# A change to a kernel

A Trainium2 kernel in raw Bass. Each change is traced through the code before it is run; then its result is given, and at the end why.

## The inputs

From the reference program:

~~~python
D_MODEL = 1024
BATCH = 1
SEQ = 256
DEPTH = 2
N_MIXERS = 2
N_EVEN = (DEPTH + 1) // 2
N_ODD = DEPTH // 2
NORM_EPS = 1e-6
RWKV_HEAD_DIM = 64
RWKV_HEADS = D_MODEL // RWKV_HEAD_DIM
LORA_DECAY = 64
LORA_AAA = 64
LORA_MV = 32
LORA_GATE = 160
LNX_EPS = 64e-5
N_SHIFT_MIX = 6
S5_GROUP = 16
S5_GROUPS = D_MODEL // S5_GROUP
S5_STATE = 64
S5_DT_MIN = 1e-3
S5_DT_MAX = 1e-1
S5_EIG_MAX = -1e-4
D_FF = 2816
N_EXPERTS = 8
TOP_K = 2
D_EXPERT = 3584
MOE_BLOCK = 256
kernel_name = 'rwkv7_s5_moe_hybrid'
~~~

The reference program's inputs, by name, type and shape:

~~~text
x: float32 [1, 256, 1024]
norm_mix: float32 [2, 1024]
norm_ffn: float32 [2, 1024]
final_norm: float32 [1024]
rwkv_mu: float32 [1, 6, 1024]
rwkv_w_rkv: float32 [1, 3, 1024, 1024]
rwkv_w0: float32 [1, 1024]
rwkv_w1: float32 [1, 1024, 64]
rwkv_w2: float32 [1, 64, 1024]
rwkv_a0: float32 [1, 1024]
rwkv_a1: float32 [1, 1024, 64]
rwkv_a2: float32 [1, 64, 1024]
rwkv_g1: float32 [1, 1024, 160]
rwkv_g2: float32 [1, 160, 1024]
rwkv_k_k: float32 [1, 1024]
rwkv_k_a: float32 [1, 1024]
rwkv_r_k: float32 [1, 16, 64]
rwkv_lnx_w: float32 [1, 1024]
rwkv_lnx_b: float32 [1, 1024]
rwkv_w_o: float32 [1, 1024, 1024]
rwkv_v0: float32 [0, 1024]
rwkv_v1: float32 [0, 1024, 32]
rwkv_v2: float32 [0, 32, 1024]
s5_lam_re: float32 [1, 64, 64]
s5_lam_im: float32 [1, 64, 64]
s5_log_step: float32 [1, 64]
s5_b_re: float32 [1, 64, 64, 16]
s5_b_im: float32 [1, 64, 64, 16]
s5_c_re: float32 [1, 64, 16, 64]
s5_c_im: float32 [1, 64, 16, 64]
s5_d: float32 [1, 1024]
s5_w_glu: float32 [1, 1024, 2048]
s5_b_glu: float32 [1, 2048]
ffn_gate: float32 [1, 1024, 2816]
ffn_up: float32 [1, 1024, 2816]
ffn_down: float32 [1, 2816, 1024]
moe_router: float32 [1, 1024, 8]
moe_gate: float32 [1, 8, 1024, 3584]
moe_up: float32 [1, 8, 1024, 3584]
moe_down: float32 [1, 8, 3584, 1024]
~~~

## The kernel

This version passes the check below. Parts that the changes do not touch are left out, as marked.

~~~python
from contextlib import ExitStack
import math
import numpy as np
import concourse.bass as bass
from concourse import mybir
F32 = mybir.dt.float32
I32 = mybir.dt.int32
U32 = mybir.dt.uint32
ALU = mybir.AluOpType
ACT = mybir.ActivationFunctionType
F32R = mybir.dt.float32r
AX_X = mybir.AxisListType.X
P = 128
D = 1024
T = 256
KC = D // P
HEADS, HD = 16, 64
FF, FE, NEXP = 2816, 3584, 8
STATES = 64
CH = 64
# ... lines 21 to 26 left out
NGLU = 8
NRING = 4
# ... lines 29 to 32 left out
NQ = 4
# ... lines 34 to 40 stand in the diff
          "k_k", "k_a", "r_k", "ln_w", "ln_b", "s5_d", "glu_a", "glu_b"]
C_ID, C_ONE, C_HEAD, C_M2, C_EYE, C_LVL = 0, 128, 256, 384, 512, 576
C_CUM = C_LVL + LEVELS * CH
C_IOTA = C_CUM + 128
C_TOK = C_IOTA + 128
C_E8 = C_TOK + 256
C_RST = C_E8 + 8
C_HSEL = C_RST + 512
C_SPR = C_HSEL + 64
C_END = C_SPR + 256
# ... lines 51 to 73 left out
def build(nc, xT, prm_d, con_d, wsq, wffn, wglu, wmoe, lora1_d, lora2_d, s5p_d, s5b_d, s5c_d, rout_d, out_d):
    with ExitStack() as ctx:
        base = 16512
        usable = 229368
        def at(name, shape, dt, off_kb=None, off=None):
            o = base + (int(off_kb * 1024) if off is None else off)
            n = int(np.prod(shape[1:])) * 4
            assert o + n <= usable, (name, o, n)
            return nc.alloc_sbuf_tensor_at(name, shape, dt, offset=o)
        names = {}
        def S(name):
            if name not in names:
                names[name] = ctx.enter_context(nc.semaphore(name))
            return names[name]
        RING = at("RING", [P, NRING, NARROW], F32, 0)
        RLO = at("RLO", [P, NRING, NARROW], F32R, 0)
        RHI = at("RHI", [P, 2, NARROW], F32R, 32)
# ... lines 91 to 96 left out
        CON = at("CON", [P, C_END], F32, 80)
# ... lines 98 to 133 left out
        AR = at("AR", [P, KC, 2, 2, 2, CH], F32, r(64))
        WC = at("WC", [P, KC, 4], F32, off=r(116) * 1024)
# ... lines 136 to 155 left out
        WOH = [at(f"WOH{n}", [P, NARROW], F32R, o) for n, o in enumerate((48, r(104)))]
# ... lines 157 to 163 left out
        BK = [CW[:, STEP], CW[:, 0], BK2[:, :, :, :]]
# ... lines 165 to 186 left out
        S5P = at("S5P", [P, 3, 32], F32, r(112))
# ... lines 188 to 218 stand in the diff
        head_ones = CON[:, C_HEAD:C_HEAD + P]
        def prm(name, j=None):
            o = PARAMS.index(name) * KC
            if j is None:
                return PRM[:, o:o + KC].unsqueeze(2).to_broadcast([P, KC, T])
# ... lines 224 to 226 left out
        def flat(ap):
            return ap.rearrange("p a b -> p (a b)")
        def item(n):
            return RING[:, n % NRING, :], S(f"f_in{n % NRING}"), 16 * (n // NRING + 1)
        def glu_in(t):
            if t < NRING:
# ... lines 233 to 246 stand in the diff
        RG_AT = (None, 0, 2, 1)
        G_BANK = (5, 6, 7, 3)
        W_BANK = (6, 0, 1, 2)
        SUM_BANK = (7, 7, 3, 0, 4)
        SPREAD_BANK = {0: 3, 1: 3, 2: 4, 4: 0}
# ... lines 252 to 255 left out
        def spread_scale(n, chunks):
            first = SPREAD_BANK[n]
            return PS[:, first:first + 4, 0:QT].unsqueeze(1).to_broadcast([P, chunks, 4, QT])
        halves = (slice(0, KC // 2), slice(KC // 2, KC))
        block = ctx.enter_context(nc.Block())
        def chain(eng, name):
            count = [0]
            def link(ins):
                count[0] += 1
                ins.then_inc(S(name), 1)
                eng.wait_ge(S(name), count[0])
            return link
        @block.sync
        def _(sp):
# ... lines 270 to 281 left out
            for n in range(NRING, NSQ):
                sp.wait_ge(S("used"), n - NRING + 1)
                load(n, wsq[ORDER[n]])
            for t in range(NFFN):
                if t < 2:
                    sp.wait_ge(S("used"), 13 + t)
                else:
                    sp.wait_ge(S("f_alo"), 2 * (t - 1))
                sp.dma_start(FRA[:, t % 2, :], wffn[t][:, 0:NARROW]).then_inc(S(f"fa_in{t % 2}"), 16)
                if t < 2:
                    sp.wait_ge(S("used"), 15)
                else:
                    sp.wait_ge(S("f_blo"), t - 1)
                sp.dma_start(FRB[:, t % 2, :], wffn[t][:, NARROW:WIDE]).then_inc(S(f"fb_in{t % 2}"), 16)
            sp.wait_ge(S("used"), NSQ + NFFN)
            for t in range(NGLU):
# ... lines 298 to 327 stand in the diff
                pair = slice(2 * g, 2 * g + 2)
                sp.wait_ge(S("n_out"), 24 + 2 * (g + 1))
                sp.dma_start(out_d[:, pair, :], HN[:, pair, :]).then_inc(S("out_sent"), 16)
            sp.wait_ge(S("out_sent"), 16 * NG)
        @block.scalar
        def _(act):
            def square(n, sq, chunks):
                act.activation(flat(sq[:, chunks, :]), flat(HT[:, chunks, :]), ACT.Square).then_inc(S("sq"), 1)
# ... lines 336 to 341 stand in the diff
                act.wait_ge(S(f"x_in{n}"), 16)
                square(0, XX, h)
            act.wait_ge(S("const_in"), 16)
            for j in range(KC):
                if j == KC // 2:
                    root(0)
                act.activation(HNP[:, j, 1:T + 1], HT[:, j, :], ACT.Copy, scale=prm("mix0", j)).then_inc(S("x_gain"), 1)
# ... lines 349 to 545 left out
            for t in range(NFFN):
# ... lines 547 to 552 left out
                act.activation(FHH[:, t % 2, :], FHF[:, t % 2, :], ACT.Copy).then_inc(S("f_hh"), 1)
# ... lines 554 to 564 left out
            root(2)
# ... lines 566 to 588 stand in the diff
            act.wait_ge(S("t_rstd"), 1)
            for b in range(2):
                act.wait_ge(S("xt_ps"), b + 1)
                act.activation(XTOK[:, b, :], flat(PS[:, 1 + 3 * b:3 + 3 * b, :]), ACT.Copy, scale=RT[:, b, 13, 0:1])\
# ... lines 593 to 649 stand in the diff
            root(4)
        @block.tensor
        def _(pe):
            def norm_part(n, sq, part, start, stop, per=1):
                pe.wait_ge(S("sq"), (0, 2, 6, 10, 17)[n] + part + 1)
                one = ONE0[:, :] if n == 0 else ones
                for k in range(part * per, part * per + per):
                    for q in range(4):
                        mm = pe.matmul(PS[32 * q:32 * q + 32, SUM_BANK[n], 0:QT], one[:, 0:32], sq[:, k, q * QT:(q + 1) * QT],
# ... lines 659 to 1107 left out
            for g in range(NG):
# ... lines 1109 to 1115 stand in the diff
                    if part == 0 or cc == 0:
                        pe.wait_ge(S("n_out"), 16 + (c + 1 if part == 0 else KC))
                    for m in range(2):
                        for i in range(STEP):
                            for q in range(NQ):
                                first = m * T + cc * CHUNKS
                                mm = pe.matmul(PS[:, 4 * part + q, first:first + CHUNKS], BBT[STEP - 1 - i][strip(q), m, c, :],
                                               by_step(HN[strip(q), c, :])[:, :, i], start=i == 0, stop=i == STEP - 1,
                                               tile_position=(32 * q, 0), skip_group_check=True)
                                if cc == 3 and m == 1 and i == STEP - 1:
                                    mm.then_inc(S("bu_ps"), 1)
            def taps(part):
                for c in range(4 * part, 4 * part + 4):
                    pe.wait_ge(S("s_lin"), c // 2 + 1)
                    for d in range(STEP):
                        for q in range(NQ):
                            out = by_step(PS[strip(q), c // 2, c % 2 * T:(c % 2 + 1) * T])
                            pe.matmul(out[:, :, d:STEP], TAP[c // 4][strip(q), c % 4, d, :],
                                      by_step(HN[strip(q), c, :])[:, :, 0:STEP - d], start=c % 2 == 0 and d == 0, stop=False,
                                      tile_position=(32 * q, 32 * q), skip_group_check=True)
# ... lines 1136 to 1196 left out
            def turn_tokens(b, chunks):
                for k in chunks:
                    tr = pe.transpose(PS[:, 1 + 3 * b + k // 4, k % 4 * P:(k % 4 + 1) * P], HG[:, k, b * P:(b + 1) * P], ident)
# ... lines 1200 to 1202 left out
            route_part(NGLU - 1).then_inc(S("logits"), 1)
            square_part(NGLU - 1).then_inc(S("n_sum"), 1)
# ... lines 1205 to 1207 left out
            cum, m0, m1 = CON[:, C_CUM:C_CUM + P], RT[:, 0, 5, 0:8], RT[:, 1, 5, 0:8]
            pe.matmul(PS[:, 7, 0:16].rearrange("p (b e) -> p b e", b=2), cum, RT[:, :, 5, 0:8], start=True, stop=True,
                      skip_group_check=True)
# ... lines 1211 to 1266 stand in the diff
                    out = half(5 + n // 2 % 2, n % 2)
                    pe.matmul(out, OH[:, n * P:(n + 1) * P], SELT[:, :], start=True, stop=False)
# ... lines 1269 to 1291 stand in the diff
            pe.wait_ge(S("xt_sb"), 2)
            gather(0)
            pe.wait_ge(S("pos"), 1)
            block(0, True, False)
# ... lines 1296 to 1314 stand in the diff
                    mm = pe.matmul(out, OL[:, n * P:(n + 1) * P], SELT[:, :], start=False, stop=True)
                mm.then_inc(S("scat_ps"), 1)
            norm(4, SQE)
        @block.vector
        def _(dve):
            link = chain(dve, "dve_chain")
            tt, ts, stt = dve.tensor_tensor, dve.tensor_scalar, dve.scalar_tensor_tensor
            banks0, banks4 = flat(PS[:, 0:4, :]), flat(PS[:, 4:8, :])
            def scale_of_tokens(n):
                dve.wait_ge(S("n_sum"), SUMMED[n])
                ts(NT[:, 0:QT], PS[:, SUM_BANK[n], 0:QT], 1.0 / D, NORM_EPS, ALU.mult, ALU.add).then_inc(S("n_var"), 1)
# ... lines 1326 to 1704 left out
            for n in range(2 * NQ):
                if n < 2 * NQ - 1:
                    turn_by(n + 1)
# ... lines 1708 to 1723 stand in the diff
                dve.wait_ge(S("g_mul"), t + 1)
# ... lines 1725 to 1740 stand in the diff
                link(dve.max(RT[:, b, 1, 0:8], RT[:, b, 0, 0:8]))
            dve.wait_ge(S("n_sum"), SUMMED[3])
            ts(both(12, 1), PS[:, 3, 0:2].rearrange("p (b e) -> p b e", b=2), 1.0 / D, NORM_EPS, ALU.mult, ALU.add)\
# ... lines 1744 to 1757 left out
            link(stt(POS[:, :, 0:8], PS[:, 7, 0:16].rearrange("p (b e) -> p b e", b=2), 1.0, both(5), ALU.add, ALU.mult))
            def slots(col):
                for n in range(2):
                    ts(SEL[:, n, :], iota1, POS[:, n, bass.ds(col, 1)], None, ALU.is_equal).then_inc(S("sel"), 1)
# ... lines 1762 to 1771 stand in the diff
            link(tt(both(9, 1), both(8, 1), both(7, 1), ALU.mult))
# ... lines 1773 to 1867 stand in the diff
# ... lines 1868 to 1874 left out
        def _(pool):
# ... lines 1876 to 1904 left out
            for n in range(2 * NQ):
# ... lines 1906 to 1909 left out
                for x, trig in ((SPC, COS), (SPS, SIN)):
                    tt(x[:, :, :], SGS[:, v, :, :], trig[:, n:n + 1, :].to_broadcast([P, 2, T]), ALU.mult).then_inc(S("s_prod"), 1)
# ... lines 1912 to 1914 left out
                tt(PQ[:, q, 0, :], SPC[:, 0, :], SPS[:, 1, :], ALU.subtract).then_inc(S("s_prod"), 1)
# ... lines 1916 to 1922 stand in the diff
                tt(HN[:, h, :], HT[:, h, :], of_half, ALU.mult).then_inc(S("end_g"), 1)
def kernel(**inputs):
# ... lines 1925 to 1927 left out
    col = lambda v: v.reshape(KC, P).T
# ... lines 1929 to 1973 left out
~~~

## The check

Each version is built for the chip and then run in the instruction-level simulator with its race detector on. The run must end, and the outputs must be finite and agree with the reference within bounds. A version can fail by a data race, a semaphore race, a deadlock, NaN or inf, wrong values, a read of memory that it has not written, or a refusal by the build. The simulator fills memory that was never written with NaN and refuses most reads of bytes that still belong to an earlier tile.

## Change 1, to the kernel above

~~~diff
--- before.py
+++ after.py
@@ -34,7 +34,13 @@
 CHUNKS = T // STEP
 FM = FE // P
 NP = FM // 2
-PAIR_SLOT = (0, 1, 2, 3, 0, 1, 2, 0, 1, 2, 0, 1, 2, 3)
+SLOTS = 96
+STRIPS = SLOTS // 32
+GROUPS = FM * STRIPS // 4
+RA, RB = 7, 7
+LAG = 3
+MORE = 5
+GU_BANK = (0, 1, 4)
 WIDE, NARROW = 3 * D, 2 * D
 LEVELS = 6
 PARAMS = ["mix0", "mix1", "ffn0", "ffn1", "final", "mu0", "mu1", "mu2", "mu3", "mu4", "mu5", "w0", "a0",
@@ -188,31 +194,27 @@
         S5T = at("S5T", [P, 21, 32], F32, off=r(112) * 1024 + 384)
         DD = at("DD", [P, KC, 32], F32, off=r(115) * 1024 + 512)
         E32 = at("E32", [P, 32], F32, off=r(115) * 1024 + 384)
-        EXA = [at(f"EXA{n}", [P, 2, NARROW], F32, o) for n, o in enumerate((r(0), r(16), r(32), 0))]
-        EXB = [at(f"EXB{n}", [P, 2, D], F32, o) for n, o in enumerate((r(48), r(100), 16, r(64)))]
-        LOA = [at(f"LOA{n}", [P, 2, NARROW], F32R, o) for n, o in enumerate((r(0), r(16), r(32), 0))]
-        LOB = [at(f"LOB{n}", [P, 2, D], F32R, o) for n, o in enumerate((r(48), r(100), 16, r(64)))]
-        WH = at("WH", [P, 4, WIDE], F32R, 24)
-        SEL = at("SEL", [P, 2, P], F32, r(60))
-        SELT = at("SELT", [P, T], F32R, r(61))
-        MSG = at("MSG", [P, 2, P], F32, r(62))
-        MHF = at("MHF", [P, 2, P], F32, r(63))
-        XTOK = at("XTOK", [P, 2, D], F32, r(72))
-        XGH = at("XGH", [P, KC, P], F32R, r(80))
-        XGL = at("XGL", [P, KC, P], F32R, r(84))
-        MHH = at("MHH", [P, 2, P], F32R, r(88))
-        MHL = at("MHL", [P, 2, P], F32R, r(89))
-        OH = at("OH", [P, D], F32R, r(92))
-        OL = at("OL", [P, D], F32R, r(96))
-        SQE = at("SQE", [P, KC, T], F32, r(100))
+        EXA = [at(f"EXA{n}", [P, 2, NARROW], F32, o) for n, o in enumerate((r(0), r(16), r(32), 0, 16, 32, 48))]
+        EXB = [at(f"EXB{n}", [P, D], F32, o) for n, o in enumerate((r(48), r(52), r(72), r(76), r(96), r(100), 64))]
+        SEL = at("SEL", [P, 2, SLOTS], F32, r(70))
+        SELT = at("SELT", [SLOTS, T], F32R, r(71))
+        MSG = at("MSG", [P, P], F32, r(104))
+        MHF = at("MHF", [P, P], F32, off=r(104) * 1024 + 512)
+        MHT = at("MHT", [P, FM // 7 * SLOTS], F32, r(105))
+        XTOK = at("XTOK", [P, 2, D], F32, r(56))
+        XGT = at("XGT", [P, KC, SLOTS], F32, r(64))
+        OH = at("OH", [SLOTS, D], F32R, r(80))
+        OL = at("OL", [SLOTS, D], F32R, r(84))
+        OQ = at("OQ", [SLOTS, D // 4], F32, r(88))
+        SQE = at("SQE", [P, KC, T], F32, r(0))
         HG = at("HG", [P, KC, T], F32, r(80))
         RT = at("RT", [P, 2, 16, 16], F32, r(109))
-        POS = at("POS", [P, 2, 16], F32, r(111))
-        GAT = at("GAT", [P, 2, 16], F32, off=r(111) * 1024 + 128)
-        GSL = at("GSL", [P, 1], F32, off=r(111) * 1024 + 256)
-        GCOL = at("GCOL", [P, 2, 1], F32, off=r(111) * 1024 + 384)
-        META = at("META", [1, 24], I32, off=r(111) * 1024 + 416)
-        OV = at("OV", [P, 16, 8], F32, off=r(111) * 1024 + 512)
+        POS = at("POS", [P, 2, 24], F32, r(111))
+        GAT = at("GAT", [P, 2, 24], F32, off=r(111) * 1024 + 192)
+        GSL = at("GSL", [SLOTS, 1], F32, off=r(111) * 1024 + 384)
+        GCOL = at("GCOL", [P, 2, 1], F32, off=r(111) * 1024 + 416)
+        META = at("META", [1, 28], I32, off=r(111) * 1024 + 448)
+        OV = at("OV", [P, 14, 8], F32, off=r(111) * 1024 + 576)
         IDX = at("IDX", [P, 2, 8], U32, r(112))
         PS = ctx.enter_context(nc.psum_tensor("PS", [P, 8, 512], F32))
         ident, ones = CON[:, C_ID:C_ID + P], CON[:, C_ONE:C_ONE + P]
@@ -233,14 +235,16 @@
                 return S(f"f_in{t}"), 16 * (len(range(t, NSQ, NRING)) + 1)
             part = "ab"[(t - NRING) // 2]
             return S(f"f{part}_in{t % 2}"), 16 * (NFFN // 2 + 1)
-        def expert_in(part, b, n):
-            slot = PAIR_SLOT[n // 2]
-            turn = PAIR_SLOT[:n // 2].count(slot) + 1
-            return S(f"m{part}_in{slot}"), (b * PAIR_SLOT.count(slot) + turn) * 16
-        def slot_before(p):
-            return max(x for x in range(p - NP, p) if PAIR_SLOT[x % NP] == PAIR_SLOT[p])
-        def after(b, p):
-            return (b, p) if p < NP else (b + 1, p - NP)
+        def rows_in(b, p):
+            return S(f"ma_in{p % RA}"), (b * (NP // RA) + p // RA + 1) * 16
+        def down_in(b, i):
+            of_ring, turn = i % RB, (b * (FM // RB) + i // RB + 1) * 16
+            if of_ring < NRING:
+                return S(f"f_in{of_ring}"), turn + glu_in(of_ring)[1]
+            return S(f"mb_in{of_ring}"), turn
+        def pair_done(b, p):
+            return b * GROUPS + 3 * (p // 2) + 2 + p % 2
+        strip = lambda q: slice(32 * q, 32 * q + 32)
         ROUNDS = {4: (0, 0), 5: (0, 2), 6: (None, 0), 8: (1, 0), 9: (1, 2), 10: (2, 0), 11: (2, 2), 12: (3, 0), 13: (3, 2)}
         TURNED = (0, 6, 10, 14)
         Y_BANK = (4, 0, 1, 2)
@@ -298,30 +302,33 @@
                 sp.dma_start(GLUW[:, t, :], wglu[t]).then_inc(glu_in(t)[0], 16)
             def load_a(b, p, ex):
                 two = wmoe[bass.ds(ex * FM + 2 * p, 2)].rearrange("e p c -> p e c")
-                sp.dma_start(EXA[PAIR_SLOT[p]][:, :, :], two[:, :, 0:NARROW]).then_inc(expert_in("a", b, 2 * p)[0], 16)
-            def load_b(b, p, ex):
-                two = wmoe[bass.ds(ex * FM + 2 * p, 2)].rearrange("e p c -> p e c")
-                sp.dma_start(EXB[PAIR_SLOT[p]][:, :, :], two[:, :, NARROW:WIDE]).then_inc(expert_in("b", b, 2 * p)[0], 16)
+                sp.dma_start(EXA[p % RA][:, :, :], two[:, :, 0:NARROW]).then_inc(rows_in(b, p)[0], 16)
+            def load_b(b, i, ex):
+                one = wmoe[bass.ds(ex * FM + i, 1)].rearrange("e p c -> p (e c)")
+                sp.dma_start(EXB[i % RB][:, :], one[:, NARROW:WIDE]).then_inc(down_in(b, i)[0], 16)
             def load_block(b, ex, first=False):
-                for p in range(NP + 1):
+                for p in range(NP + LAG):
                     if p < NP:
-                        if not first or slot_before(p) >= 0:
-                            sp.wait_ge(S("m_ps2"), b * NP + slot_before(p) + 1)
-                        elif p == 3:
-                            sp.wait_ge(S("glu_used"), 2)
+                        if p >= RA:
+                            sp.wait_ge(S("m_gu"), pair_done(b, p - RA))
+                        elif not first:
+                            sp.wait_ge(S("m_gu"), pair_done(b - 1, p - RA + NP))
+                        elif p >= 3:
+                            sp.wait_ge(S("glu_used"), 2 * (p - 3) + 1)
                         load_a(b, p, ex)
-                    if p > 0:
-                        if not first or slot_before(p - 1) >= 0:
-                            sp.wait_ge(S("m_used"), b * NP + slot_before(p - 1) + 1)
-                        elif p == 4:
-                            sp.wait_ge(S("glu_used"), NGLU)
-                        load_b(b, p - 1, ex)
+                    if p >= LAG:
+                        for i in (2 * (p - LAG), 2 * (p - LAG) + 1):
+                            if not first or i >= RB:
+                                sp.wait_ge(S("m_used"), b * FM + i - RB + 1)
+                            elif i == RB - 1:
+                                sp.wait_ge(S("glu_used"), NGLU)
+                            load_b(b, i, ex)
             sp.wait_ge(S("yq_ps"), KC)
             load_block(0, 0, True)
             for b in range(1, NEXP - 1):
                 load_block(b, b)
             sp.wait_ge(S("meta"), 1)
-            last_block = sp.value_load(META[0:1, 0:1], min_val=NEXP - 1, max_val=NEXP + 2)
+            last_block = sp.value_load(META[0:1, 0:1], min_val=NEXP - 1, max_val=NEXP - 1 + MORE)
             with sp.Fori(NEXP - 1, last_block + 1) as b:
                 load_block(b, sp.value_load(META[0:1, bass.ds(b + 1, 1)], min_val=0, max_val=NEXP - 1))
             for g in range(NG):
@@ -336,6 +343,7 @@
             def root(n):
                 act.wait_ge(S("n_var"), SUMMED[n])
                 act.activation(NT[:, 0:QT], NT[:, 0:QT], ACT.Sqrt).then_inc(S("n_std"), 1)
+            act.sem_inc(S("o_hi"), 1)
             act.wait_ge(S("padded"), 1)
             act.activation(NT[:, 0:1], ONE0[:, 0:1], ACT.Sqrt)
             for n, h in enumerate(halves):
@@ -566,23 +574,12 @@
             for c in range(0, KC, 2):
                 act.wait_ge(S("yq_ps"), c + 2)
                 act.activation(flat(HN[:, c:c + 2, :]), PS[:, c // 2, :], ACT.Gelu_apprx_tanh).then_inc(S("s_y"), 1)
-            def hi_a(b, n):
-                act.wait_ge(*expert_in("a", b, n))
-                act.activation(WH[:, n % 4, 0:NARROW], EXA[PAIR_SLOT[n // 2]][:, n % 2, :], ACT.Copy).then_inc(S("m_ahi"), 1)
-            def hi_b(b, n):
-                act.wait_ge(*expert_in("b", b, n))
-                act.activation(WH[:, n % 4, NARROW:WIDE], EXB[PAIR_SLOT[n // 2]][:, n % 2, :], ACT.Copy).then_inc(S("m_bhi"), 1)
             for t in range(NGLU):
                 act.wait_ge(S("glu_used"), t + 1)
                 act.activation(GSG[:, t % 4, :], half(4 + t % 4, 1), ACT.Sigmoid, bias=prm("glu_b", t)).then_inc(S("g_sig"), 1)
                 if t < NGLU - 1:
                     act.wait_ge(S("h_out"), 8 + t + 1)
                     square(3, SQG, slice(t, t + 1))
-                if t in (4, 5):
-                    hi_a(0, t - 4)
-                    hi_b(0, t - 4)
-                elif t == 6:
-                    hi_a(0, 2)
             act.activation(RT[:, 0, 14, 0:1], ones[:, 0:1], ACT.Sqrt)
             act.wait_ge(S("n_var"), SUMMED[3])
             act.activation(RT[:, :, 12, 0:1], RT[:, :, 12, 0:1], ACT.Sqrt).then_inc(S("n_std"), 1)
@@ -593,57 +590,51 @@
                    .then_inc(S("xt_sb"), 1)
             act.wait_ge(S("mask"), 2)
             act.activation(RT[:, :, 7, 0:1], RT[:, :, 6, 0:1], ACT.Exp).then_inc(S("gate_exp"), 1)
+            def gate(b, g):
+                act.wait_ge(S("m_gu"), b * GROUPS + g + 1)
+                if g > 0 or not isinstance(b, int) or b > 0:
+                    act.wait_ge(S("m_mul"), b * GROUPS + g)
+                act.activation(MSG[:, :], PS[:, GU_BANK[g % 3], 0:P], ACT.Silu).then_inc(S("m_silu"), 1)
             def gathered(b):
-                act.wait_ge(S("xg_ps"), b + 2)
-                act.activation(flat(XGH[:, :, :]), flat(PS[:, 5:7, :]), ACT.Copy).then_inc(S("xg_hi"), 1)
-            def gate(b, p):
-                act.wait_ge(S("m_ps2"), b * NP + p + 1)
-                act.activation(MSG[:, :, :], PS[:, p % 2, :].rearrange("p (e t) -> p e t", e=2)[:, :, 0:P], ACT.Silu)\
-                   .then_inc(S("m_silu"), 1)
-            def turned(b, p):
-                act.wait_ge(S("ht_ps"), b * NP + p + 1)
-                act.activation(flat(MHH[:, :, :]), PS[:, 4, 0:2 * P], ACT.Copy).then_inc(S("m_hh"), 1)
-            def step(b, p, first, last):
-                fresh = first and p == 0
-                gate(b, p)
-                if p == NP - 1 and not last:
-                    gathered(b + 1)
-                if p + 2 < NP or not last:
-                    hi_a(*after(b, p + 2)[:1], 2 * after(b, p + 2)[1])
-                if p == 0 and not first:
-                    act.wait_ge(S("m_used"), b * NP)
-                    act.activation(OH[:, :], flat(PS[:, 2:4, :]), ACT.Copy, scale=GSL[:, 0:1]).then_inc(S("o_hi"), 1)
-                if p + 2 < NP or not last:
-                    hi_a(after(b, p + 2)[0], 2 * after(b, p + 2)[1] + 1)
-                turned(b, p)
-                if p + 1 < NP or not last:
-                    if not fresh:
-                        act.wait_ge(S("m_used"), b * NP + p)
-                    for e in range(2):
-                        hi_b(after(b, p + 1)[0], 2 * after(b, p + 1)[1] + e)
-                if p == 3:
-                    act.wait_ge(S("selt_ps"), b + 1)
-                    act.activation(SELT[:, :], PS[:, 7, 0:T], ACT.Copy).then_inc(S("selt"), 1)
+                act.wait_ge(S("xg_ps"), b + 1)
+                act.activation(flat(XGT[:, halves[1], :]), PS[:, 6, 0:4 * SLOTS], ACT.Copy).then_inc(S("xg_act"), 1)
+            def turned(b, g):
+                act.wait_ge(S("ht_ps"), b * GROUPS + g + 1)
+                act.activation(MHT[:, g % 3 * P:(g % 3 + 1) * P], PS[:, 7, 384:512], ACT.Copy).then_inc(S("m_ht"), 1)
+            def out_high(blocks):
+                act.wait_ge(S("m_used"), blocks * FM)
+                act.activation(OH[:, 0:768], flat(PS[:, 2:4, :])[0:SLOTS, 0:768], ACT.Copy, scale=GSL[:, 0:1]).then_inc(S("o_hi"), 1)
+                act.wait_ge(S("o_q"), blocks * STRIPS)
+                act.activation(OH[:, 768:D], OQ[:, :], ACT.Copy, scale=GSL[:, 0:1]).then_inc(S("o_hi"), 1)
             def steps(b, first, last):
-                for p in range(NP):
-                    step(b, p, first, last)
+                for g in range(GROUPS):
+                    if g > 0 or not first:
+                        turned(b, g - 1)
+                    gate(b, g)
+                    if g == 0 and not first:
+                        out_high(b)
+                    if g == GROUPS - 1 and not last:
+                        gathered(b + 1)
+                    if g == 5:
+                        act.wait_ge(S("selt_ps"), b + 1)
+                        act.activation(SELT[:, :], PS[0:SLOTS, 7, 0:T], ACT.Copy).then_inc(S("selt"), 1)
             act.wait_ge(S("xg_ps"), 1)
-            act.activation(flat(XGH[:, halves[0], :]), PS[:, 5, :], ACT.Copy).then_inc(S("xg_hi"), 1)
-            act.wait_ge(S("xg_ps"), 2)
-            act.activation(flat(XGH[:, halves[1], :]), PS[:, 6, :], ACT.Copy).then_inc(S("xg_hi"), 1)
-            hi_a(0, 3)
+            act.activation(flat(XGT[:, halves[1], :]), PS[:, 6, 0:4 * SLOTS], ACT.Copy).then_inc(S("xg_act"), 1)
             steps(0, True, False)
             for b in range(1, NEXP - 2):
                 steps(b, False, False)
             act.wait_ge(S("meta"), 1)
-            last_block = act.value_load(META[0:1, 0:1], min_val=NEXP - 1, max_val=NEXP + 2)
+            last_block = act.value_load(META[0:1, 0:1], min_val=NEXP - 1, max_val=NEXP - 1 + MORE)
             with act.Fori(NEXP - 2, last_block) as b:
                 steps(b, False, False)
             steps(last_block, False, True)
+            turned(last_block, GROUPS - 1)
             act.activation(NT[:, 0:1], ones[:, 0:1], ACT.Sqrt)
-            for n in range(2):
+            for n, cols in enumerate((slice(512, 768), slice(0, 512))):
                 act.wait_ge(S("end_ps"), n + 1)
-                act.activation(OH[:, n * 512:(n + 1) * 512], PS[:, 2 + n, :], ACT.Copy, scale=GSL[:, 0:1]).then_inc(S("o_hi"), 1)
+                act.activation(OH[:, cols], flat(PS[:, 2:4, :])[0:SLOTS, cols], ACT.Copy, scale=GSL[:, 0:1]).then_inc(S("o_hi"), 1)
+            act.wait_ge(S("o_q"), last_block * STRIPS + STRIPS)
+            act.activation(OH[:, 768:D], OQ[:, :], ACT.Copy, scale=GSL[:, 0:1]).then_inc(S("o_hi"), 1)
             for n, h in enumerate(halves):
                 act.wait_ge(S("h_moe"), 2 * last_block + n + 3)
                 square(4, SQE, h)
@@ -1109,7 +1100,6 @@
                 norm_part(2, SQ2, g, g == 0, g == NG - 1, 2)
             spread_rows(2)
             by_step = lambda x: x.rearrange("p (n i) -> p n i", i=STEP)
-            strip = lambda q: slice(32 * q, 32 * q + 32)
             def drive(part):
                 for cc in range(4):
                     c = 4 * part + cc
@@ -1211,56 +1201,63 @@
             pe.matmul(PS[:, 7, 8:16], ones, m0, start=False, stop=True, skip_group_check=True).then_inc(S("logits"), 1)
             pe.matmul(PS[:, 0, 32:40], ones, m0, start=True, stop=False)
             pe.matmul(PS[:, 0, 32:40], ones, m1, start=False, stop=True).then_inc(S("logits"), 1)
-            def gate_up(b, p, turn_of=None):
-                pe.wait_ge(S("m_alo"), b * FM + 2 * p + 2)
+            def gate_up(b, g, turn_of=None):
+                quad, r = divmod(g, 3)
+                if r < 2:
+                    pe.wait_ge(*rows_in(b, 2 * quad + r))
                 for k in range(KC):
                     if k == KC // 2 and turn_of:
+                        if g == 6:
+                            pe.wait_ge(S("gsl"), b + 1)
                         turn(*turn_of)
-                    elif k == KC // 2:
-                        pe.wait_ge(S("xg_lo"), 2)
-                    cols = slice(k * T, (k + 1) * T)
-                    hi, lo = WH[:, 2 * (p % 2):2 * (p % 2) + 2, cols], LOA[PAIR_SLOT[p]][:, :, cols]
-                    for m, (x, w) in enumerate(((XGH, hi), (XGH, lo), (XGL, hi))):
-                        mm = pe.matmul(PS[:, p % 2, :], x[:, k, :], w, start=k == 0 and m == 0, stop=k == KC - 1 and m == 2)
-                mm.then_inc(S("m_ps2"), 1)
-            def turn(b, p):
-                pe.wait_ge(S("m_mul"), b * NP + p + 1)
-                for e in range(2):
-                    tr = pe.transpose(PS[:, 4, e * P:(e + 1) * P], MHF[:, e, :], ident)
-                tr.then_inc(S("ht_ps"), 1)
-            def down_part(p, e, c, start, stop):
-                cols = slice(c * 512, (c + 1) * 512)
-                hi, lo = WH[:, (2 * p + e) % 4, NARROW + c * 512:NARROW + (c + 1) * 512], LOB[PAIR_SLOT[p % NP]][:, e, cols]
-                for m, (x, w) in enumerate(((MHH, hi), (MHH, lo), (MHL, hi))):
-                    mm = pe.matmul(PS[:, 2 + c, :], x[:, e, :], w, start=start and m == 0, stop=stop and m == 2,
-                                   skip_group_check=True)
+                    for a in range(4):
+                        e, s = divmod(4 * r + a, STRIPS)
+                        mm = pe.matmul(PS[strip(a), GU_BANK[r], 0:T], XGT[:, k, strip(s)],
+                                       EXA[(2 * quad + e // 2) % RA][:, e % 2, k * T:(k + 1) * T], start=k == 0, stop=k == KC - 1,
+                                       tile_position=(0, 32 * a), skip_group_check=True)
+                mm.then_inc(S("m_gu"), 1)
+            def turn(b, g):
+                pe.wait_ge(S("m_mul"), b * GROUPS + g + 1)
+                for a in range(4):
+                    mm = pe.matmul(PS[strip(a), 7, 384:512], MHF[:, strip(a)], ident, start=True, stop=True,
+                                   tile_position=(0, 32 * a), skip_group_check=True)
+                mm.then_inc(S("ht_ps"), 1)
+            def down_region(i, r, start, stop):
+                for a in range(4):
+                    quarter, s = (r, a) if a < STRIPS else (STRIPS, r)
+                    mm = pe.matmul(PS[strip(a), 2 + r // 2, r % 2 * 256:(r % 2 + 1) * 256],
+                                   MHT[:, i % 4 * SLOTS + 32 * s:i % 4 * SLOTS + 32 * s + 32],
+                                   EXB[i % RB][:, quarter * 256:(quarter + 1) * 256], start=start and r != 1, stop=stop,
+                                   tile_position=(0, 32 * a), skip_group_check=True)
                 return mm
-            def down(b, p):
-                pe.wait_ge(S("m_blo"), b * FM + 2 * p + 2)
-                pe.wait_ge(S("m_hl"), b * NP + p + 1)
-                for e in range(2):
-                    for c in range(2):
-                        mm = down_part(p, e, c, p == 0 and e == 0, p % NP == NP - 1 and e == 1)
+            def down(b, i):
+                pe.wait_ge(*down_in(b, i))
+                for r in range(STRIPS):
+                    mm = down_region(i, r, i == 0, i == FM - 1)
                 mm.then_inc(S("m_used"), 1)
+            def downs_after(b, g):
+                pe.wait_ge(S("m_ht"), b * GROUPS + g + 1)
+                quad, r = divmod(g, 3)
+                for i in ((0,), (1,), (2, 3))[r]:
+                    down(b, 4 * quad + i)
             def gather(b):
                 pe.wait_ge(S("sel"), 3 * b + 2)
                 for k in range(KC):
                     for n in range(2):
-                        mm = pe.matmul(PS[:, 5 + k // 4, k % 4 * P:(k % 4 + 1) * P], XTOK[:, n, k * P:(k + 1) * P],
-                                       SEL[:, n, :], start=n == 0, stop=n == 1)
-                    if isinstance(b, int) and b == 0 and k == KC // 2 - 1:
-                        mm.then_inc(S("xg_ps"), 1)
+                        for a in range(4):
+                            first = k * P + 32 * a
+                            mm = pe.matmul(PS[strip(a), 5 + k // 4, k % 4 * SLOTS:(k % 4 + 1) * SLOTS], XTOK[:, n, first:first + 32],
+                                           SEL[:, n, :], start=n == 0, stop=n == 1, tile_position=(0, 32 * a), skip_group_check=True)
                 mm.then_inc(S("xg_ps"), 1)
             def slots_back(b):
                 pe.wait_ge(S("sel"), 3 * b + 3)
                 for n in range(2):
-                    pe.transpose(PS[:, 7, n * P:(n + 1) * P], SEL[:, n, :], ident)
+                    pe.transpose(PS[0:SLOTS, 7, n * P:(n + 1) * P], SEL[:, n, :], ident)
                 for n in range(2):
-                    mm = pe.matmul(PS[:, 7, T:T + 1], SEL[:, n, :], GCOL[:, n, :], start=n == 0, stop=n == 1,
+                    mm = pe.matmul(PS[0:SLOTS, 7, T:T + 1], SEL[:, n, :], GCOL[:, n, :], start=n == 0, stop=n == 1,
                                    skip_group_check=True)
                 mm.then_inc(S("selt_ps"), 1)
             def scatter(blocks, part):
-                pe.wait_ge(S("o_lo"), blocks)
                 if part == 1:
                     pe.wait_ge(S("h_moe"), 2 * blocks + 1)
                 for n in range(4 * part, 4 * part + 4):
@@ -1269,23 +1266,27 @@
                     mm = pe.matmul(out, OL[:, n * P:(n + 1) * P], SELT[:, :], start=False, stop=True)
                 mm.then_inc(S("scat_ps"), 1)
             def block(b, first, last):
-                pe.wait_ge(S("xg_lo"), 1 if first else b + 2)
-                for p in range(NP):
-                    if p > 0:
-                        gate_up(b, p, (b, p - 1))
-                        if p == 1 and not first:
+                pe.wait_ge(S("xg_act"), 1 if first else b + 1)
+                pe.wait_ge(S("xg_dve"), 1 if first else b + 1)
+                for g in range(GROUPS):
+                    if g == 0 and first:
+                        gate_up(b, 0)
+                    elif g == 0:
+                        gate_up(b, 0, (b, -1))
+                        pe.wait_ge(S("m_ht"), b * GROUPS)
+                        for i in (FM - 2, FM - 1):
+                            down(b - 1, i)
+                    else:
+                        gate_up(b, g, (b, g - 1))
+                        if g == 1 and not first:
+                            pe.wait_ge(S("o_lo"), 2 * b)
                             scatter(b, 0)
-                        down(b, p - 1)
-                        if p == 1 and not first:
+                        downs_after(b, g - 1)
+                        if g == 2 and not first:
                             scatter(b, 1)
-                    elif first:
-                        gate_up(b, 0)
-                    else:
-                        gate_up(b, 0, (b, -1))
-                        down(b, -1)
-                    if p == 3:
+                    if g == 5:
                         slots_back(b)
-                    if p == NP - 2 and not last:
+                    if g == GROUPS - 4 and not last:
                         if not first:
                             pe.wait_ge(S("h_moe"), 2 * b + 2)
                         gather(b + 1)
@@ -1296,19 +1297,21 @@
             for b in range(1, NEXP - 2):
                 block(b, False, False)
             pe.wait_ge(S("meta"), 1)
-            last_block = pe.value_load(META[0:1, 0:1], min_val=NEXP - 1, max_val=NEXP + 2)
+            last_block = pe.value_load(META[0:1, 0:1], min_val=NEXP - 1, max_val=NEXP - 1 + MORE)
             with pe.Fori(NEXP - 2, last_block) as b:
                 block(b, False, False)
             block(last_block, False, True)
-            turn(last_block, NP - 1)
-            pe.wait_ge(S("m_blo"), last_block * FM + FM)
-            pe.wait_ge(S("m_hl"), last_block * NP + NP)
-            for c in range(2):
-                for e in range(2):
-                    mm = down_part(NP - 1, e, c, False, e == 1)
+            turn(last_block, GROUPS - 1)
+            pe.wait_ge(S("m_ht"), last_block * GROUPS + GROUPS)
+            for i in (FM - 2, FM - 1):
+                pe.wait_ge(*down_in(last_block, i))
+            for regions in ((2,), (0, 1)):
+                for r in regions:
+                    for i in (FM - 2, FM - 1):
+                        mm = down_region(i, r, False, i == FM - 1)
                 mm.then_inc(S("end_ps"), 1)
             for part in range(2):
-                pe.wait_ge(S("o_lo"), last_block + part + 1)
+                pe.wait_ge(S("o_lo"), 2 * last_block + part + 1)
                 for n in range(4 * part, 4 * part + 4):
                     out = half((5, 0)[part] + n // 2 % 2, n % 2)
                     pe.matmul(out, OH[:, n * P:(n + 1) * P], SELT[:, :], start=True, stop=False)
@@ -1708,16 +1711,6 @@
                 scan(n)
                 if n < 2 * NQ - 1:
                     rotate(n + 1)
-            def lo_a(b, n):
-                dve.wait_ge(S("m_ahi"), b * FM + n + 1)
-                slot = PAIR_SLOT[n // 2]
-                tt(LOA[slot][:, n % 2, :], EXA[slot][:, n % 2, :], WH[:, n % 4, 0:NARROW].bitcast(F32), ALU.subtract)\
-                    .then_inc(S("m_alo"), 1)
-            def lo_b(b, n):
-                dve.wait_ge(S("m_bhi"), b * FM + n + 1)
-                slot = PAIR_SLOT[n // 2]
-                tt(LOB[slot][:, n % 2, :], EXB[slot][:, n % 2, :], WH[:, n % 4, NARROW:WIDE].bitcast(F32), ALU.subtract)\
-                    .then_inc(S("m_blo"), 1)
             for t in range(NGLU):
                 dve.wait_ge(S("g_sig"), t + 1)
                 stt(GHF[:, t % 4, :], half(4 + t % 4, 0), prm("glu_a", t), GSG[:, t % 4, :], ALU.add, ALU.mult).then_inc(S("g_mul"), 1)
@@ -1725,16 +1718,11 @@
                 tt(HT[:, t, :], HT[:, t, :], GHF[:, t % 4, :], ALU.add).then_inc(S("h_out"), 1)
                 dve.wait_ge(S("h_out"), 8 + t + 1)
                 ts(HG[:, t, :], HT[:, t, :], prm("ffn1", t), None, ALU.mult).then_inc(S("hg"), 1)
-                if t in (4, 5):
-                    lo_a(0, t - 4)
-                    lo_b(0, t - 4)
-                elif t == 6:
-                    lo_a(0, 2)
             tt(SQG[:, NGLU - 1, :], HT[:, NGLU - 1, :], HT[:, NGLU - 1, :], ALU.mult).then_inc(S("hg"), 1)
             both = lambda n, w=8: RT[:, :, n, 0:w]
             wide = lambda n, c=0: RT[:, :, n, c:c + 1].to_broadcast([P, 2, 8])
             iota8 = CON[:, C_E8:C_E8 + 8].unsqueeze(1).to_broadcast([P, 2, 8])
-            iota1 = CON[:, C_TOK:C_TOK + P]
+            iota1 = CON[:, C_TOK:C_TOK + SLOTS]
             dve.wait_ge(S("logits"), 1)
             link(dve.tensor_copy(both(0), PS[:, 0, 0:16].rearrange("p (b e) -> p b e", b=2)))
             for b in range(2):
@@ -1762,10 +1750,12 @@
             def slot_gates(col):
                 dve.tensor_copy(GCOL[:, :, :], GAT[:, :, bass.ds(col, 1)]).then_inc(S("sel"), 1)
             slots(0)
-            v = lambda n, w=8: OV[0:1, n, 0:w]
+            over, rank, pick = OV[0:1, 0:2, :], OV[0:1, 2:4, :], OV[0:1, 4:6, :]
             dve.wait_ge(S("logits"), 3)
-            ts(v(0), PS[0:1, 0, 32:40], float(P), None, ALU.is_gt).then_inc(S("pos"), 1)
-            link(ts(POS[:, :, 8:16], POS[:, :, 0:8], -float(P), None, ALU.add))
+            ts(OV[0:1, 0, :], PS[0:1, 0, 32:40], float(SLOTS), None, ALU.is_gt).then_inc(S("pos"), 1)
+            ts(OV[0:1, 1, :], PS[0:1, 0, 32:40], float(2 * SLOTS), None, ALU.is_gt).then_inc(S("pos"), 1)
+            for n in (1, 2):
+                link(ts(POS[:, :, 8 * n:8 * n + 8], POS[:, :, 0:8], -float(n * SLOTS), None, ALU.add))
             dve.wait_ge(S("gate_exp"), 1)
             link(ts(both(8, 1), both(7, 1), 1.0, None, ALU.add))
             link(dve.reciprocal(both(8, 1), both(8, 1)))
@@ -1773,95 +1763,94 @@
             link(tt(both(10), both(3), wide(8), ALU.mult))
             link(tt(both(11), both(4), wide(9), ALU.mult))
             link(tt(GAT[:, :, 0:8], both(10), both(11), ALU.add))
-            link(dve.tensor_copy(GAT[:, :, 8:16], GAT[:, :, 0:8]))
+            for n in (1, 2):
+                link(dve.tensor_copy(GAT[:, :, 8 * n:8 * n + 8], GAT[:, :, 0:8]))
             slot_gates(0)
             def blocks_in_order():
-                link(dve.tensor_tensor_scan(v(1), CON[0:1, C_ONE:C_ONE + 8], v(0), 0.0, ALU.mult, ALU.add))
-                link(tt(v(1), v(1), v(0), ALU.mult))
-                link(dve.tensor_reduce(OV[0:1, 4, 0:1], v(0), AX_X, ALU.add))
-                link(ts(OV[0:1, 4, 0:1], OV[0:1, 4, 0:1], float(NEXP - 1), None, ALU.add))
-                for k in range(3):
-                    link(ts(v(3), v(1), float(k + 1), None, ALU.is_equal))
-                    link(tt(v(3), v(3), CON[0:1, C_E8:C_E8 + 8], ALU.mult))
-                    link(dve.tensor_reduce(OV[0:1, 2, k:k + 1], v(3), AX_X, ALU.add))
-                link(ts(OV[0:1, 2, 4:7], OV[0:1, 2, 0:3], float(NEXP), None, ALU.add))
-                link(dve.tensor_copy(META[0:1, 0:1], OV[0:1, 4, 0:1]))
+                wide_row = lambda x: x.rearrange("p a b -> p (a b)")
+                experts = CON[0:1, C_E8:C_E8 + 8].unsqueeze(1).to_broadcast([1, 2, 8])
+                link(dve.tensor_tensor_scan(wide_row(rank), CON[0:1, C_ONE:C_ONE + 16], wide_row(over), 0.0, ALU.mult, ALU.add))
+                link(tt(rank, rank, over, ALU.mult))
+                link(dve.tensor_reduce(OV[0:1, 8, 0:1], wide_row(over), AX_X, ALU.add))
+                link(ts(OV[0:1, 8, 0:1], OV[0:1, 8, 0:1], float(NEXP - 1), None, ALU.add))
+                for k in range(MORE):
+                    link(ts(wide_row(pick), wide_row(rank), float(k + 1), None, ALU.is_equal))
+                    link(tt(OV[0:1, 6:8, :], pick, experts, ALU.mult))
+                    link(dve.tensor_reduce(OV[0:1, 9, k:k + 1], wide_row(OV[0:1, 6:8, :]), AX_X, ALU.add))
+                    link(tt(wide_row(pick), wide_row(pick), CON[0:1, C_TOK + 7:C_TOK + 23], ALU.mult))
+                    link(dve.tensor_reduce(OV[0:1, 10, k:k + 1], wide_row(pick), AX_X, ALU.add))
+                link(dve.tensor_copy(META[0:1, 0:1], OV[0:1, 8, 0:1]))
                 link(dve.tensor_copy(META[0:1, 1:9], CON[0:1, C_E8:C_E8 + 8]))
-                link(dve.tensor_copy(META[0:1, 9:12], OV[0:1, 2, 0:3]))
-                link(dve.tensor_copy(META[0:1, 12:20], CON[0:1, C_E8:C_E8 + 8]))
-                dve.tensor_copy(META[0:1, 20:23], OV[0:1, 2, 4:7]).then_inc(S("meta"), 1)
-            def product(b, p):
-                dve.wait_ge(S("m_silu"), b * NP + p + 1)
-                tt(MHF[:, :, :], MSG[:, :, :], PS[:, p % 2, :].rearrange("p (e t) -> p e t", e=2)[:, :, P:2 * P], ALU.mult)\
-                    .then_inc(S("m_mul"), 1)
-            def turned(b, p):
-                dve.wait_ge(S("m_hh"), b * NP + p + 1)
-                tt(flat(MHL[:, :, :]), PS[:, 4, 0:2 * P], flat(MHH[:, :, :]).bitcast(F32), ALU.subtract).then_inc(S("m_hl"), 1)
+                link(dve.tensor_copy(META[0:1, 9:9 + MORE], OV[0:1, 9, 0:MORE]))
+                link(dve.tensor_copy(META[0:1, 14:22], CON[0:1, C_E8:C_E8 + 8]))
+                dve.tensor_copy(META[0:1, 22:22 + MORE], OV[0:1, 10, 0:MORE]).then_inc(S("meta"), 1)
+            def product(b, g):
+                dve.wait_ge(S("m_silu"), b * GROUPS + g + 1)
+                if g > 0 or not isinstance(b, int) or b > 0:
+                    dve.wait_ge(S("ht_ps"), b * GROUPS + g)
+                tt(MHF[:, :], MSG[:, :], PS[:, GU_BANK[g % 3], P:2 * P], ALU.mult).then_inc(S("m_mul"), 1)
             def gathered(b):
-                dve.wait_ge(S("xg_hi"), b + 2)
-                tt(flat(XGL[:, :, :]), flat(PS[:, 5:7, :]), flat(XGH[:, :, :]).bitcast(F32), ALU.subtract).then_inc(S("xg_lo"), 1)
+                dve.wait_ge(S("xg_ps"), b + 1)
+                dve.tensor_copy(flat(XGT[:, halves[0], :]), PS[:, 5, 0:4 * SLOTS]).then_inc(S("xg_dve"), 1)
+            def last_quarter(n):
+                dve.tensor_copy(OQ[strip(n), :], flat(PS[:, 2:4, :])[96:128, n * 256:(n + 1) * 256]).then_inc(S("o_q"), 1)
             def out_low(blocks):
-                dve.wait_ge(S("o_hi"), blocks)
-                stt(OL[:, :], flat(PS[:, 2:4, :]), GSL[:, 0:1], OH[:, :].bitcast(F32), ALU.mult, ALU.subtract)\
+                dve.wait_ge(S("m_used"), blocks * FM)
+                for n in range(STRIPS):
+                    last_quarter(n)
+                dve.wait_ge(S("o_hi"), 2 * blocks)
+                stt(OL[:, 0:768], flat(PS[:, 2:4, :])[0:SLOTS, 0:768], GSL[:, 0:1], OH[:, 0:768].bitcast(F32), ALU.mult, ALU.subtract)\
                     .then_inc(S("o_lo"), 1)
+                dve.wait_ge(S("o_hi"), 2 * blocks + 1)
+                stt(OL[:, 768:D], OQ[:, :], GSL[:, 0:1], OH[:, 768:D].bitcast(F32), ALU.mult, ALU.subtract).then_inc(S("o_lo"), 1)
             def add(blocks, part):
                 h = halves[part]
                 dve.wait_ge(S("scat_ps"), 2 * blocks + 1 + part)
                 tt(flat(HT[:, h, :]), flat(HT[:, h, :]), flat(PS[:, 5:7, :]), ALU.add).then_inc(S("h_moe"), 1)
-            def step(b, p, first, last):
-                product(b, p)
-                if p == NP - 1 and not last:
-                    gathered(b + 1)
-                if p == 1 and not first:
-                    add(b, 0)
-                more_a, more_b = p + 2 < NP or not last, p + 1 < NP or not last
-                if more_a:
-                    lo_a(after(b, p + 2)[0], 2 * after(b, p + 2)[1])
-                if p == 0 and not first:
-                    out_low(b)
-                if p == 1 and not first:
-                    add(b, 1)
-                if more_a:
-                    lo_a(after(b, p + 2)[0], 2 * after(b, p + 2)[1] + 1)
-                turned(b, p)
-                if more_b:
-                    for e in range(2):
-                        lo_b(after(b, p + 1)[0], 2 * after(b, p + 1)[1] + e)
-                if p == 3:
-                    dve.wait_ge(S("selt"), b + 1)
-                    dve.tensor_copy(GSL[:, :], PS[:, 7, T:T + 1]).then_inc(S("gsl"), 1)
-                if p == 4 and not last:
-                    dve.wait_ge(S("gsl"), b + 1)
-                    col = b + 1 if isinstance(b, int) else \
-                        dve.value_load(META[0:1, bass.ds(b + 13, 1)], min_val=0, max_val=2 * NEXP - 1)
-                    slots(col)
-                    slot_gates(col)
             def steps(b, first, last):
-                for p in range(NP):
-                    step(b, p, first, last)
-                    if p == 5 and first:
-                        dve.wait_ge(S("pos"), 1)
+                for g in range(GROUPS):
+                    product(b, g)
+                    if g == 0 and not first:
+                        out_low(b)
+                    if g in (1, 2) and not first:
+                        add(b, g - 1)
+                    if g == 5:
+                        dve.wait_ge(S("selt"), b + 1)
+                        dve.tensor_copy(GSL[:, :], PS[0:SLOTS, 7, T:T + 1]).then_inc(S("gsl"), 1)
+                    if g == 8 and not last:
+                        dve.wait_ge(S("gsl"), b + 1)
+                        col = b + 1 if isinstance(b, int) else \
+                            dve.value_load(META[0:1, bass.ds(b + 15, 1)], min_val=0, max_val=3 * NEXP - 1)
+                        slots(col)
+                        slot_gates(col)
+                    if g == 9 and first:
+                        dve.wait_ge(S("pos"), 2)
                         blocks_in_order()
-            dve.wait_ge(S("xg_hi"), 1)
-            tt(flat(XGL[:, halves[0], :]), PS[:, 5, :], flat(XGH[:, halves[0], :]).bitcast(F32), ALU.subtract)\
-                .then_inc(S("xg_lo"), 1)
-            dve.wait_ge(S("xg_hi"), 2)
-            tt(flat(XGL[:, halves[1], :]), PS[:, 6, :], flat(XGH[:, halves[1], :]).bitcast(F32), ALU.subtract)\
-                .then_inc(S("xg_lo"), 1)
-            lo_a(0, 3)
+                    if g == GROUPS - 1 and not last:
+                        gathered(b + 1)
+            dve.wait_ge(S("xg_ps"), 1)
+            dve.tensor_copy(flat(XGT[:, halves[0], :]), PS[:, 5, 0:4 * SLOTS]).then_inc(S("xg_dve"), 1)
             steps(0, True, False)
             for b in range(1, NEXP - 2):
                 steps(b, False, False)
             dve.wait_ge(S("meta"), 1)
-            last_block = dve.value_load(META[0:1, 0:1], min_val=NEXP - 1, max_val=NEXP + 2)
+            last_block = dve.value_load(META[0:1, 0:1], min_val=NEXP - 1, max_val=NEXP - 1 + MORE)
             with dve.Fori(NEXP - 2, last_block) as b:
                 steps(b, False, False)
             steps(last_block, False, True)
-            for n in range(2):
-                dve.wait_ge(S("o_hi"), last_block + n + 1)
-                cols = slice(n * 512, (n + 1) * 512)
-                stt(OL[:, cols], PS[:, 2 + n, :], GSL[:, 0:1], OH[:, cols].bitcast(F32), ALU.mult, ALU.subtract)\
-                    .then_inc(S("o_lo"), 1)
+            def low_of(cols):
+                return stt(OL[:, cols], flat(PS[:, 2:4, :])[0:SLOTS, cols], GSL[:, 0:1], OH[:, cols].bitcast(F32), ALU.mult, ALU.subtract)
+            dve.wait_ge(S("end_ps"), 1)
+            last_quarter(2)
+            dve.wait_ge(S("o_hi"), 2 * last_block + 2)
+            low_of(slice(512, 768))
+            dve.wait_ge(S("end_ps"), 2)
+            last_quarter(0)
+            last_quarter(1)
+            dve.wait_ge(S("o_hi"), 2 * last_block + 3)
+            low_of(slice(0, 512)).then_inc(S("o_lo"), 1)
+            dve.wait_ge(S("o_hi"), 2 * last_block + 4)
+            stt(OL[:, 768:D], OQ[:, :], GSL[:, 0:1], OH[:, 768:D].bitcast(F32), ALU.mult, ALU.subtract).then_inc(S("o_lo"), 1)
             for n, h in enumerate(halves):
                 dve.wait_ge(S("scat_ps"), 2 * last_block + 3 + n)
                 bank = (5, 0)[n]
@@ -1916,7 +1905,7 @@
                 tt(PQ[:, q, 1, :], SPS[:, 0, :], SPC[:, 1, :], ALU.add).then_inc(S("s_prod"), 1)
             gain = PARAMS.index("final") * KC
             pool.wait_ge(S("meta"), 1)
-            last_block = pool.value_load(META[0:1, 0:1], min_val=NEXP - 1, max_val=NEXP + 2)
+            last_block = pool.value_load(META[0:1, 0:1], min_val=NEXP - 1, max_val=NEXP - 1 + MORE)
             for n, h in enumerate(halves):
                 pool.wait_ge(S("h_moe"), 2 * last_block + n + 3)
                 of_half = PRM[:, gain + 4 * n:gain + 4 * n + 4].unsqueeze(2).to_broadcast([P, KC // 2, T])
~~~

### Trace

1. Hunks in order.
- Constants: SLOTS 96, STRIPS 3, FM 28, NP 14, GROUPS 21, RA = RB = 7, LAG 3, MORE 5, GU_BANK (0, 1, 4).
- Buffers: EXA becomes seven 16 KiB slots and EXB seven 4 KiB slots. WH, LOA, LOB and the XG/MH splits go; XGT, MHT and OQ arrive; POS, GAT, META and OV are resized.
- Helpers: `rows_in` on `ma_in0..6`, `down_in` on `f_in0..3` and `mb_in4..6`, `pair_done`.
- SP: load order and waits.
- ACT: `o_hi` seed, gate, turned, out_high, tail.
- PE: column-tiled gate_up, turn, down, gather, scatter, with banks 0, 1, 4, 7, 2, 3, 5, 6.
- DVE: overflow counts, product, OQ copies, out_low. Pool: the bound on `last_block`.

2. Small-buffer bytes in r(111): POS 192, GAT to 384, GSL to 388, GCOL 416 to 424, META 448 to 560, OV 576 + 14*32 = 1024. This ends exactly at r(112), where IDX starts. MSG and MHF fill r(104) to r(105), and MHT takes 1536 bytes after that. OH, OL and OQ sit over HG, but are first written in block 1, after HG is spent. The other lifetimes at r(72) and r(96) are in left-out lines.

3. Are five overflow blocks enough? There are 512 assignments, at most 256 per expert. Six extra blocks would need at least 6*97 = 582 rows, or 193+193+97+97 = 580, or 193*3 = 579. The maximum is therefore 5, and `last_block` is at most 12. META indices b+1 <= 13 and b+15 <= 26 lie below 28. META[14:22] holds columns 0..7; the overflow columns come from C_TOK+7, which is 8.. if C_TOK counts from 1, as the name `iota1` implies.

4. Gate_up mapping. Group r covers tasks 4r..4r+3, with e,s = divmod(task, 3). r=0 needs pair 2q; r=1 needs pair 2q+1 as well, and r=2 only pair 2q+1. Waits occur at r=0 and r=1, before those reads. `pair_done` gives 3q+2 for an even pair (last read at r=1) and 3q+3 for an odd one. Both match.

5. Turn: out[32a+i, j] = MHF[j, 32a+i], a full transpose. MHT column (4r+a)*32 equals e*96+32s, which `down_region` reads. After group 0 down 0 is ready, after group 1 down 1, after group 2 downs 2 and 3. Can ACT overwrite a strip still needed? turned(3) writes columns 0:128 after `ht_ps` from gate_up(4), which follows downs 2 and 3 in PE order. The Trainium skill states that matmuls complete in program order, so this is ordered.

6. Bits of banks 2 and 3: `start=start and r != 1`. Region 0 clears the bits of bank 2 in each quadrant, region 1 overwrites under clear bits, and region 2 clears bank 3. The skill's zero region (2 KiB bank times written quadrants) supports this. Region a=3 holds quarter 3 of strip r, which `last_quarter(r)` moves to OQ strip r.

7. Bank 7: turn uses columns 384:512, slots_back columns 0:257. Before slots_back at g=5, downs_after(4) waits `m_ht`, so ACT has read group 4. Before turn(5) in gate_up(6), PE waits `gsl` b+1, which follows the SELT and GSL reads. Closed. Bank 0: the second overflow `ts` reads PS[0:1, 0, 32:40] while PE waits only `pos` 1. Block 0 also waits `xg_dve` 1, whose copy is later in DVE's strict FIFO; that closes it.

8. GU bank reuse: gate_up(g+3) follows turn(g), which waited `m_mul`, so the product has been read. 21 is divisible by 3, so the rotation continues across blocks.

9. Counts. `o_hi` is seeded to 1; block 1 makes it 2 and 3, matching waits 2*1 and 2*1+1. The tail gives 2L+2, 2L+3, 2L+4. `o_lo` reaches 2L, then 2L+1 and 2L+2. `o_q` is 3 per block. `xg_ps`, `xg_act` and `xg_dve` are one per block. At g=0 ACT runs turned, gate, out_high; PE supplies downs 26 and 27 after gate_up(0); DVE supplies `o_q`. No cycle is found.

10. SP in block 0. At p=3 it waits `glu_used` 1; at p=4, 3; p=5, 5; p=6, 7. Does EXA[3] at 0..16 KiB need 2? GLUW's address is left out. Before the change EXB[2] at 16..24 was loaded after `glu_used` 2, and EXB[6] at 64 now waits for 8; both fit GLUW at 8..72, where 1, 3, 5, 7 suffice. No fault can be rested here.

11. `down_in` for slots 0..3: `return S(f"f_in{of_ring}"), turn + glu_in(of_ring)[1]`. These semaphores also carry the GLU loads, whose target is `16 * (len(range(t, NSQ, NRING)) + 1)`, called G below. At p=3 the only GLU wait passed is `glu_used` >= 1, then load_b(0,0) and load_b(0,1) issue. Slot 0: GLU tile 0 is used, so its wait on `f_in0` is past. Slot 1: tile 1 need not be used yet, while load_b(0,1) adds 16 to `f_in1`. The consumer's wait on `f_in1` >= G for tile 1 may still be open.

12. At p=4, `glu_used` >= 3 covers tile 2 on `f_in2` but not tile 3 on `f_in3`, and load_b(0,3) increments it. Does anything else order these? In block 0, `if not first or i >= RB` is false for i=1 and i=3, and `i == RB - 1` is only 6. SP never waits on `f_in1` itself. Earlier uses of the ring were safe because `load(n, ...)` waited on `used`.

13. Could the same queue order close it? The Trainium skill says DMA completion is not FIFO per issuing engine, and that with two DMAs in flight on one semaphore a wait can pass on the later one's increments. So the wait for G can be met by mixed increments. The PE lines that consume GLUW are left out; an early wait there for tiles 1 and 3 would close it, but no printed line does.

14. Weighing: slot mapping, PSUM reuse and tail counts close. The fault met first is the shared `f_in1`, then `f_in3`: increments of load_b unordered with the GLU wait. In simulated time the GLU tiles probably landed long before, so values would likely stay right and only the detector would object. The forecast is a semaphore race, with real doubt from the unseen GLU waits.

Verdict before the run: it fails with a semaphore race (chance of passing: 45 in 100).

### Result

The version passed the check. It also gave the right result on a Trainium2 chip.

## Why change 1 passed

A near version failed with a data race:

~~~text
PsumBankConflict: PSUM bank conflict (core 0): PE WRITE(PS) and the earlier DVE READ(PS) both use PSUM bank 7, partitions 0-31, and nothing orders them: the earlier instruction is DVE instruction #694 and engine PE is only synchronized with DVE instructions through #693.
Prior Instruction I-20239 : DVE TensorCopy wait:S[selt]>=1 out=[dt.float32@GSL_190_set:[[1, 96], [1, 1]]] in=[dt.float32@PS_set+3840:[[4096, 96], [1, 1]]]  update:S[gsl]++1
[cut]
~~~

From that version to this one (the hunks that bear on the fault; 7 others are left out):

~~~diff
--- before.py
+++ after.py
@@ -615,5 +616,5 @@
                     if g == GROUPS - 1 and not last:
                         gathered(b + 1)
-                    if g == 6:
+                    if g == 5:
                         act.wait_ge(S("selt_ps"), b + 1)
                         act.activation(SELT[:, :], PS[0:SLOTS, 7, 0:T], ACT.Copy).then_inc(S("selt"), 1)
@@ -1208,4 +1208,6 @@
                 for k in range(KC):
                     if k == KC // 2 and turn_of:
+                        if g == 6:
+                            pe.wait_ge(S("gsl"), b + 1)
                         turn(*turn_of)
                     for a in range(4):
@@ -1812,5 +1815,5 @@
                     if g in (1, 2) and not first:
                         add(b, g - 1)
-                    if g == 6:
+                    if g == 5:
                         dve.wait_ge(S("selt"), b + 1)
                         dve.tensor_copy(GSL[:, :], PS[0:SLOTS, 7, T:T + 1]).then_inc(S("gsl"), 1)
~~~

Most fragile is bank 7. `slots_back` at g == 5 puts the transposed SEL in columns 0:256 and the gates in column 256. ACT copies the first to SELT, DVE the second to GSL, while `turn` keeps writing columns 384:512 of the same bank.

The near version's message names DVE's GSL copy, `wait:S[selt]>=1`, as #694. PE was synchronized only through #693, likely `product`, whose `m_mul` is all that `turn` waits for. With the copies at `if g == 6:`, the copy follows product(0, 6), so the unordered write is likely turn(0, 6). Disjoint columns do not help: the Trainium skill's PSUM page says two engines collide per bank and 32-partition quadrant.

Here `pe.wait_ge(S("gsl"), b + 1)` stands before `turn` when g == 6, that is before turn(b, 5). GSL is copied once a block, so b + 1 is exact, and its wait on `selt` puts the ACT read first too.

That wait needs the move to `if g == 5:`. DVE then copies after product(5), which needs only gate_up(5), and `slots_back` precedes gate_up(6). With the copies left at g == 6, product(6) would need gate_up(6), whose middle holds the wait: a deadlock (not run).

The trace in hindsight. Step 14 went wrong: it called a fault what steps 11 to 13 had left as a possibility, and rested the forecast on it. Those steps quote `return S(f"f_in{of_ring}"), turn + glu_in(of_ring)[1]` and find that no printed line puts PE's GLU waits before load_b(0, 1) and load_b(0, 3). The counts are right: `glu_used` 1 and 3 do not by themselves show tiles 1 and 3 waited for. But PE's GLU loop is left out, as step 13 itself says, and step 14 took absence from the print as absence from the kernel. A wait for tile t + 1 made before tile t's `glu_used` would close both cases; that is a possibility, not a finding. The run reported no such race, and the printed lines could only leave the question open.

Step 10's "GLUW at 8..72" is likewise a guess, as the address is left out. Step 2 is wrong that OQ sits over HG: HG is 8 KiB from r(80) and ends at r(88), where OQ begins; only OH and OL lie over it. Step 7 found the real hazard and named the wait that closes it, but never tested the new wait against the g == 5 placement for a cycle; step 9's "No cycle is found" does not mention it.

To carry over. When readers on other engines share a PSUM bank with a recurring PE write, check that PE waits on the last reader's own semaphore or on a later one that covers that reader, and that this reader can run without the PE work behind that wait. A race that only left-out waits could confirm is an open question and should not carry the forecast.
